# A change to a kernel

A Trainium2 kernel in raw Bass. Each change is traced through the code before it is run; then its result is given, and at the end why.

## The inputs

From the reference program:

~~~python
D_MODEL = 1024
BATCH = 1
SEQ = 512
DEPTH = 2
D_ATTN = 512
ATTN_HEADS = 4
ATTN_QK_DIM = 64
ATTN_V_DIM = 128
Q_BLOCK = 128
REL_BUCKETS = 32
REL_MAX_DISTANCE = 128
SUBLN_EPS = 1e-5
D_HYENA = 512
HYENA_ORDER = 2
HYENA_SHORT_CONV = 3
N_DIRS = 2
FILTER_BANDS = 16
FILTER_EMB = 2 * FILTER_BANDS + 1
FILTER_WIDTH = 64
FAST_DECAY_PCT = 0.3
SLOW_DECAY_PCT = 1.5
DECAY_TARGET = 1e-2
NORM_EPS = 1e-6
FILTER_CH = N_DIRS * HYENA_ORDER * D_HYENA
W_IN_COLS = 4 * D_ATTN + 4 * D_HYENA + 2 * D_MODEL
GDN_HEADS = 4
GDN_DK = 128
GDN_DV = 128
GDN_CHUNK = 64
CONV_K = 4
MLA_HEADS = 8
MLA_Q_LORA = 384
MLA_KV_LORA = 256
MLA_NOPE = 128
MLA_ROPE = 64
MLA_DV = 128
ROPE_THETA = 10000.0
LRU_WIDTH = 512
LRU_BLOCKS = 8
LRU_BW = LRU_WIDTH // LRU_BLOCKS
RG_C = 8.0
RMS_EPS = 1e-6
L2_EPS = 1e-6
GDN_WIDTH = GDN_HEADS * GDN_DV
MLA_WIDTH = MLA_HEADS * MLA_DV
MIX_WIDTH = GDN_WIDTH + MLA_WIDTH + LRU_WIDTH
MLA_QK = MLA_NOPE + MLA_ROPE
IN_WIDTH = sum(IN_SPLITS)
def setup_inputs(seed=0):
    out = dict(first_inputs(seed))
    for name, value in second_inputs(seed + 1).items():
        if name != "x":
            out[name + "_2"] = value
    return out
def setup_inputs(seed=0):
    import zlib
    import numpy as np
    out = dict(_drawn_inputs(seed))
    spreads = {}
    factors = {'conv_b': 6.359,
     'flt_b1': 3.507,
     'flt_b2': 2.712,
     'flt_freq': 8.0,
     'norm_gain_2': 8.0,
     'gdn_out_norm_2': 8.0,
     'mla_q_norm_2': 8.0,
     'mla_kv_norm_2': 8.0,
     'lru_conv_b_2': 4.9,
     'lru_b_r_2': 27.911,
     'lru_b_i_2': 8.0,
     'final_norm_2': 26.775}
    for name, (base, spread) in spreads.items():
        noise = np.random.default_rng([zlib.crc32(name.encode()), seed]).standard_normal(out[name].shape)
        drawn = base * np.exp(spread * noise) if base else spread * noise
        out[name] = __import__('jax').numpy.asarray(drawn.astype(out[name].dtype))
    for name, factor in factors.items():
        out[name] = (out[name] * factor).astype(out[name].dtype)
    return out
~~~

## The kernel

This version passes the check below. Parts that the changes do not touch are left out, as marked.

~~~python
import math
from contextlib import ExitStack
import numpy as np
import concourse.bass as bass
from concourse import mybir
ALU = mybir.AluOpType
ACT = mybir.ActivationFunctionType
AX = mybir.AxisListType
F32 = mybir.dt.float32
F32R = mybir.dt.float32r
P = 128
S = 512
# ... lines 13 to 15 left out
DEPTH = 2
NCONST = 5
H = 4
# ... lines 19 to 22 left out
BUCKETS = 32
# ... lines 24 to 30 left out
MH = 8
QL, KVL = 384, 256
# ... lines 33 to 45 left out
SPLIT = ("u", "q", "k", "v", "za", "zh", "gh", "ga", "lx", "gc", "gba", "lz", "mq", "mkv", "gz", "mz",
# ... lines 47 to 50 left out
    at, n = {}, 0
    for name, k in parts:
        at[name] = n
        n += k
    return at, n
COL_A, NCOL_A = columns([("pre", 8), ("post", 8), ("subln", 1), ("cw", 36), ("cb", 12), ("fb", 8)])
COL_B, NCOL_B = columns([("norm", 8), ("gw", 48), ("gout", 1), ("qn", 3), ("kvn", 2), ("lw", 16), ("lb", 4),
                         ("br", 4), ("bi", 4), ("ap", 4), ("fin", 8)])
CON, NCON = columns([("ident", P), ("incl", P), ("lvl", len(LEVELS) * P), ("neg", P), ("cos", S), ("sin", S),
                     ("t", NT)])
FILTER_OF = (1, 0)
FILTERS_AFTER = {5: (0, (0, 1)), 6: (0, (2, 3)), 9: (1, (0, 1)), 10: (1, (2, 3))}
SPECTRUM_AFTER = 8
BESIDE_HYENA = {
    (0, "ut"): [("q", 0)], (0, "us"): [("q", j) for j in range(1, 4)] + [("k", j) for j in range(4)] + [("v", 0)],
    (0, "iy"): [("v", 1)], (1, "ut"): [],
    (1, "us"): [("v", 2), ("v", 3)] + [("za", j) for j in range(4)] + [("zh", 0), ("zh", 1)],
}
BESIDE_ATTENTION = [[("gh", n)] if n < KT else [("ph", n - KT)] for n in range(H * NT)]
BESIDE_LATENT = [[] for _ in range(MH * NT)]
for _h in range(1, MH):
    BESIDE_LATENT[NT * _h] = [("mz", _h - 1)]
for _h, _n in enumerate((10, 18, 22, 26)):
    BESIDE_LATENT[_n] = [("gz", _h)]
BESIDE_STATE = [[("kn", n)] if n < 4 else [("vv", n - 4)] for n in range(NC_)]
TURN_AT = {1: "vN", 2: "kN"}
BEFORE_HEAD_NORM = [(1,), (2,), (3, 4), (5,), (6, 7)]
def psum_plan():
    jobs = [("ss", "A0")] + [("bias", h, half) for h in range(H) for half in range(2)]
    def transform(kind, l, o):
        return [(kind, l, o, n) for n in range(8)]
    for l in range(DEPTH):
        jobs += [("ss", f"A{l}")] if l else []
        for j in range(12):
            jobs += [("mlp", l, j // 2)] if j in (0, 2, 4) else []
            jobs += [("u", l, j)]
            turn, tbs = FILTERS_AFTER.get(j, (0, ()))
            jobs += [("flt", l, turn, tb, d) for tb in tbs for d in range(DIRS)]
            jobs += transform("fs", l, 0) if j == SPECTRUM_AFTER else []
        for o in range(ORDERS):
            jobs += [("ut", l, o, tb) for tb in range(4)] + [(g, l, j) for g, j in BESIDE_HYENA[o, "ut"]]
            jobs += transform("fs", l, 1) if o == 0 else []
            jobs += transform("us", l, o) + [(g, l, j) for g, j in BESIDE_HYENA[o, "us"]]
            jobs += [("iy", l, o, ct) for ct in range(4)]
            jobs += [(g, l, j) for g, j in BESIDE_HYENA[o, "iy"]] if o == 0 else []
        jobs += [("vt", l, j) for j in range(4)] + [("zh", l, j) for j in range(2, 4)]
        todo = [(h, i) for h in range(H) for i in range(NT)]
        for n, (h, i) in enumerate(todo):
# ... lines 99 to 104 left out
        jobs += [("ga", l, 0), ("o", l, H - 1)]
        for h in range(H):
            jobs += [("ga", l, j) for j in BEFORE_HEAD_NORM[h]] + [("os", l, h)]
        jobs += [("ga", l, j) for j in BEFORE_HEAD_NORM[H]]
        jobs += [(g, l, j) for g in ("pa", "wo") for j in range(KT)] + [("ps", l)]
    for l in range(DEPTH):
        jobs += [("ss", f"B{l}")] + [("lx", l, j) for j in range(4)] + [("gc", l, j) for j in range(4)]
        jobs += [("lg", l, j, gate) for j in range(4) for gate in range(2)]
        jobs += [("gc", l, j) for j in range(4, 8)] + [("gba", l)] + [("gc", l, j) for j in range(8, 12)]
        jobs += [("lz", l, j) for j in range(4)] + [("l2", l, 0), ("mq", l, 0), ("l2", l, 1), ("mq", l, 1), ("mq", l, 2)]
        jobs += [("lb", l, j) for j in range(8)] + [("gN", l)]
        jobs += [("gB", l, h, 1) for h in range(H)] + [("mkv", l, 0)]
        jobs += [("gB", l, h, 0) for h in range(H)] + [("mkv", l, 1), ("mkv", l, 2)]
        jobs += [(g, l, tt) for g in ("kk", "qk") for tt in range(NT)]
        jobs += [("qs", l), ("ks", l)] + [("X0", l, tt) for tt in range(NT)]
        for n in range(1, len(LEVELS)):
            jobs += [("P", l, n, tt) for tt in range(NT)] + ([("qr", l, n - 3)] if n >= 3 else [])
            jobs += [(TURN_AT[n], l, tt) for tt in range(NT)] if n in TURN_AT else []
            jobs += [(g, l, n, tt) for tt in range(NT) for g in (("dXT", "dX") if n < len(LEVELS) - 1 else ("dXT",))]
        jobs += [("qr", l, 3)] + [(g, l, tt) for tt in range(NT) for g in ("w", "u_")]
        for ck in range(NC_):
# ... lines 126 to 135 stand in the diff
        jobs += [("mo", l, MH - 1)]
        jobs += [("mz", l, MH - 1)] + [("wo2", l, j) for j in range(KT)]
    return jobs + [("ss", "F")]
def weight_chunks():
    split, direct = [], []
    per = {"pa": 2, "ph": 2, "qr": 2, "qn": 2, "kn": 2, "vv": 2}
    for job in psum_plan():
        g, l, n = job[0], job[1], job[-1]
        if g == "wo2":
            split += [("wo2a", l, m) for m in {0: (0, 1), 1: ()}.get(n, (n,))]
        if g in SPLIT:
            split.append(job)
        if g in per and n % per[g] == 0:
            direct.append((job, (g, l, n + per[g] - 1)))
    return split, direct
def load_order():
    at = {job: n for n, job in enumerate(psum_plan())}
    split, direct = weight_chunks()
    at.update({("wo2a", l, j): at["wo2", l, 0 if j == 1 else j] - (0.03 if j == 1 else 0.05) for l in range(DEPTH) for j in range(KT)})
    todo = [(-9, "layer", 0), (-7, "transforms", 0), (-6, "bias rows", 0)]
    todo += [(at[split[n - 4]] + 0.1 if n >= 4 else -10 if n < 2 else -8, "split", n) for n in range(len(split))]
    for n in range(len(direct)):
        todo.append((-5 if n < 2 else at[direct[n - 2][1]] + 0.2, "direct", n))
    for l in range(DEPTH):
        todo += [(at["flt", l, 0, 3, 1] + 0.3, "filter weights", l), (at["u", l, 9] + 0.3, "park", l),
                 (at["iy", l, 0, 3] + 0.3, "unpark", l),
                 (at["iy", l, 1, 3] + 0.3, "bias", l), (at["os", l, H - 1] + 0.3, "x in", f"A{l}"),
                 (at["ps", l] + 0.3, "x out", f"A{l}"), (at["mo", l, MH - 1] + 0.4, "x in", f"B{l}")]
        if l:
            todo += [(at["os", l - 1, H - 1] + 0.4, "layer", l), (at["wo2", l - 1, KT - 1] + 0.3, "x out", f"B{l - 1}")]
    todo += [(at["ps", DEPTH - 1] + 0.2, "gate blocks", 0), (at["mo", 0, MH - 1] + 0.3, "gate blocks", 1)]
# ... lines 167 to 169 left out
STEPS = {
# ... lines 171 to 179 left out
    "l2_inv": (DEPTH, 2), "on_inv": (DEPTH,), "z_silu": (DEPTH, 3), "kr_rot": (DEPTH,), "kr": (DEPTH,), "gc_mid": (DEPTH, 12),
# ... lines 181 to 185 left out
    "kr_hi": (DEPTH,), "kr_lo": (DEPTH,), "qr_hi": (DEPTH, MH), "qr_lo": (DEPTH, MH), "mmax": (DEPTH, MH, NT), "mp": (DEPTH, MH, NT), "mixed": (DEPTH, 12),
}
def program(nc, t):
    ctx = ExitStack()
    with ctx:
# ... lines 191 to 207 left out
        small = sb("small", [P, 64])
# ... lines 209 to 289 left out
        qn, kn = view({"qn": rb["lt"]}, "qn", MH, S), view({"kn": rb["XT"]}, "kn", MH, S)
        vn, PT = view({"vn": rb["q"]}, "vn", MH, S), view({"PT": rb["qg"]}, "PT", 2, 4, S)
        ob, pm = view({"ob": rb["Pm"]}, "ob", MH, S), view(rb, "spare", 3, S)
        zm, zg = qn, kn
# ... lines 294 to 304 left out
        qr_parts = typed("qr_parts", rb["Pm"], MH * S).rearrange("p (h s) -> p h s", h=MH)
        rows = typed("rows", rb["spare"], 3 * S)[0:PAIR, :].rearrange("p (n s) -> p n s", n=3)
# ... lines 307 to 318 left out
        EPS6, EPS5, ZERO, EPSL, ONE = (small[:, n:n + 1] for n in range(5))
# ... lines 320 to 350 left out
        def after(name, *index):
            return steps[name], count(name, *index)
# ... lines 353 to 356 left out
        def full(*job):
            return bank_full[PLACE[job][0]], PLACE[job][1]
        def release(*job):
            return bank_read[PLACE[job][0]]
        def read(*job):
            return bank_read[PLACE[job][0]], PLACE[job][1]
        block = ctx.enter_context(nc.Block())
        @block.sync
        def _(sp):
# ... lines 366 to 371 left out
            for kind, n in load_order():
# ... lines 373 to 415 left out
                elif kind == "gate blocks":
                    sp.wait_ge(*(full("mo", n - 1, MH - 1) if n else full("ps", DEPTH - 1)))
                    sp.dma_start(lw[:, :, :, :], t["lru_w"][n]).then_inc(lru_in, 16)
                elif kind == "x in":
# ... lines 420 to 422 left out
                    else:
                        sp.wait_ge(*full("mo", l, MH - 1))
# ... lines 425 to 443 left out
        def _(pe):
# ... lines 445 to 518 left out
            for l in range(DEPTH):
# ... lines 520 to 536 left out
                        mm(ps[:, 0:512], aT[rows_, tb:S:RES],
                           fwo[rows_, :], start=True, stop=True).then_inc(filled("flt", l, o, tb, d), 1)
                def tile(g, j):
                    if g in SPLIT:
                        split_tile(g, l, j)
                        return
                    per, kt, src = {"pa": (2, 4, za), "ph": (2, 4, uc)}[g]
                    ps = take(g, l, j)
                    w = direct_w((g, l, j - j % per), kt)
                    for k in range(kt):
                        ins = mm(ps[:, 0:S], w[:, j % per, k, :], src[:, k, :], start=k == 0, stop=k == kt - 1)
                    ins.then_inc(filled(g, l, j), 1)
                def filter_spectrum(o):
                    if l == 0 and o == 0:
                        pe.wait_ge(dft_in, 32)
                    pe.wait_ge(*after("pq1", l, o, 3))
                    for n, sums in enumerate(FS_SUMS):
                        ps = take("fs", l, o, n)
                        for k, (m, pm_, r) in enumerate(sums):
                            ins = mm(ps[:, 0:512], dft[:, m, :], pq[:, pm_, r, :], start=k == 0, stop=k == len(sums) - 1)
                        ins.then_inc(filled("fs", l, o, n), 1)
# ... lines 558 to 563 stand in the diff
                for j in range(12):
                    if j in (2, 4):
                        network(j // 2)
                    if j == 0:
                        split_pair(("u", l, 0), ("u", l, 1), ph)
                    elif j > 1:
                        split_tile("u", l, j)
                    if j == 5:
                        pe.wait_ge(*after("mlp_sb", l, 2))
                    turn, tbs = FILTERS_AFTER.get(j, (0, ()))
                    if 0 in tbs:
                        pe.wait_ge(delta_in, 64 * l + 32 * (turn + 1))
                    for tb in tbs:
                        filters(turn, tb)
                    if j == SPECTRUM_AFTER:
                        filter_spectrum(0)
                for o in range(ORDERS):
                    if o:
                        pe.wait_ge(*after("z_out", l, 0, 3))
                    else:
                        for j in range(4):
                            pe.wait_ge(*read("u", l, j))
                    for tb in range(4):
                        ps = take("ut", l, o, tb)
                        for ct in range(4):
                            ins = nc.tensor.transpose(ps[:, ct * P:(ct + 1) * P], uc[:, ct, tb:S:RES], ident)
                        ins.then_inc(filled("ut", l, o, tb), 1)
                    for g, j in BESIDE_HYENA[o, "ut"]:
# ... lines 592 to 598 stand in the diff
                    out = [take("iy", l, o, ct) for ct in range(4)]
                    for r in (0, 2, 1, 3):
                        pe.wait_ge(*after("yeo", l, o, (0, 2, 1, 3).index(r)))
                        for ct in range(4):
                            for part in range(2):
                                ins = mm(out[ct][:, r * P:(r + 1) * P], YEO[:, r, part, ct * P:(ct + 1) * P],
                                         idft[:, r, part, :], start=part == 0, stop=part == 1)
                            if r == RES - 1:
                                ins.then_inc(filled("iy", l, o, ct), 1)
                    if o == 0:
                        for g, j in BESIDE_HYENA[o, "iy"]:
                            tile(g, j)
                for h in range(H):
                    ps = take("vt", l, h)
                    pe.wait_ge(*read("v", l, h))
                    for tt in range(NT):
                        ins = nc.tensor.transpose(ps[:, tt * P:(tt + 1) * P], vA[:, h, tt * P:(tt + 1) * P], ident)
                    ins.then_inc(filled("vt", l, h), 1)
                for j in range(2, 4):
                    tile("zh", j)
                def scores(h, i):
                    for cc in range(2):
                        ps = take("s", l, h, i, cc)
                        mm(ps[:, 0:S], qA[64 * cc:64 * cc + 64, h, i * P:(i + 1) * P],
                                    kA[64 * cc:64 * cc + 64, h, :], start=True, stop=True).then_inc(filled("s", l, h, i, cc), 1)
                def turn_w(h, i):
                    ps = take("wt", l, h, i)
                    pe.wait_ge(*after("w", l, h, i))
                    for kb in range(NT):
                        ins = nc.tensor.transpose(ps[:, kb * P:(kb + 1) * P], WW[:, i % 2, kb * P:(kb + 1) * P], ident)
                    ins.then_inc(filled("wt", l, h, i), 1)
# ... lines 630 to 641 stand in the diff
                        scores(*todo[n + 1])
                    if n == KT:
                        pe.wait_ge(*after("zh_used", l, 3))
                    for g, j in BESIDE_ATTENTION[n]:
                        tile(g, j)
                    turn_w(h, i)
                    if i == 0 and h:
                        values(h - 1)
                tile("ga", 0)
                values(H - 1)
                for h in range(H):
                    for j in BEFORE_HEAD_NORM[h]:
                        tile("ga", j)
                    column_sums(("os", l, h), [(tmp[:, h % 2, :], ("o_sq", l, h))])
                for j in BEFORE_HEAD_NORM[H]:
                    tile("ga", j)
                pe.wait_ge(*after("ya", l, H - 1))
                for j in range(KT):
                    tile("pa", j)
                for j in range(KT):
                    split_tile("wo", l, j, parts=None if j else f"M{l}")
                column_sums(("ps", l), [(hs["A0"][:, 0, :], ("post_acc", l))])
            for l in range(DEPTH):
# ... lines 665 to 667 left out
                def tile(g, j=None):
                    if g in SPLIT:
                        split_tile(*((g, l) if j is None else (g, l, j)))
                        return
                    per, kt, src = {"qn": (2, 3, cq), "qr": (2, 3, cq), "kn": (2, 2, ckv)}[g]
                    ps = take(g, l, j)
                    w = direct_w((g, l, j - j % per), kt)
                    for k in range(kt):
                        ins = mm(ps[:, 0:S], w[:, j % per, k, :], src[:, k, :], start=k == 0, stop=k == kt - 1)
                    ins.then_inc(filled(g, l, j), 1)
# ... lines 678 to 680 left out
                def values_tile(h):
                    ps = take("vv", l, h)
                    w = direct_w(("vv", l, h - h % 2), 2)
# ... lines 684 to 687 left out
                    ins.then_inc(filled("vv", l, h), 1)
# ... lines 689 to 813 left out
                for ck in range(NC_):
# ... lines 815 to 824 left out
                    for h in range(H):
                        mm(out[:, h * CH:(h + 1) * CH], st[:, ck % 2, h, :], qg[:, h, ck * CH:(ck + 1) * CH],
                           start=h == 0, stop=False)
                    pe.wait_ge(*read("vn", l, ck))
                    if ck < NC_ - 1:
                        ps = take("su", l, ck)
                        for h in range(H):
                            ins = mm(ps[:, h * P:(h + 1) * P], kg[part, tt, h, :], vnew[part, tt % 2, h, :],
                                     start=True, stop=True)
                        ins.then_inc(filled("su", l, ck), 1)
                    for h in range(H):
                        ins = mm(out[:, h * CH:(h + 1) * CH], vnew[part, tt % 2, h, :], dtm[part, tt, h, part],
                                 start=False, stop=h == H - 1)
                    ins.then_inc(filled("oc", l, ck), 1)
                    for g, j in BESIDE_STATE[ck]:
                        if g == "vv":
                            values_tile(j)
                        else:
                            tile(g, j)
                for h in range(4, MH):
                    tile("kn", h)
# ... lines 846 to 855 stand in the diff
                    ps = take("ms", l, h, i)
                    mm(ps[:, 0:n], qn[:, h, i * P:(i + 1) * P], kn[:, h, 0:n], start=True, stop=False)
                    if i == 0:
                        pe.wait_ge(*after("kr_lo", l))
                        pe.wait_ge(*after("qr_lo", l, h))
                    turned = qr_parts[:, h, i * P:(i + 1) * P].bitcast(F32R)
                    mm(ps[:, 0:n], turned, kr_parts[:, 0, 0:n].bitcast(F32R), start=False, stop=False)
                    mm(ps[:, 0:n], turned, kr_parts[:, 1 + h % 2, 0:n].bitcast(F32R),
                       start=False, stop=True).then_inc(filled("ms", l, h, i), 1)
                def mturn(h, i):
                    ps = take("mt", l, h, i)
                    pe.wait_ge(*after("mp", l, h, i))
                    for kb in range(i + 1):
                        ins = nc.tensor.transpose(ps[:, kb * P:(kb + 1) * P], pm[:, (NT * h + i) % 3, kb * P:(kb + 1) * P], ident)
                    ins.then_inc(filled("mt", l, h, i), 1)
                def mvalues(h):
                    ps = take("mo", l, h)
                    pe.wait_ge(*read("mt", l, h, NT - 1))
                    for kb in range(NT):
                        ins = mm(ps[:, kb * P:S], vn[:, h, kb * P:(kb + 1) * P], PT[:, h % 2, kb, kb * P:S],
                                 start=kb == 0, stop=kb == NT - 1)
                    ins.then_inc(filled("mo", l, h), 1)
                todo = [(h, i) for h in range(MH) for i in range(NT)]
# ... lines 879 to 884 stand in the diff
                    for g, j in BESIDE_LATENT[n]:
                        tile(g, j)
                    mturn(h, i)
                    if i == 0 and h:
                        mvalues(h - 1)
                mvalues(MH - 1)
                tile("mz", MH - 1)
                own = [(oc_hi[:, j, :], oc_rest[:, j, :], ("oc_hi", l, j), ("oc_rest", l, j)) for j in range(4)] + \
                      [(oa_hi[:, j, :], oa_rest[:, j, :], ("oa_hi", l, j), ("oa_rest", l, j)) for j in range(4)]
                def own_half(j):
                    ps = take("wo2", l, j)
                    n = SPLIT_AT["wo2a", l, j]
                    hi, lo = (part[:, n % 2, :].rearrange("p (k n) -> p k n", k=KT) for part in (w_hi, w_lo))
                    pe.wait_ge(hi_done, n + 1)
                    for k, (part, rest, part_made, rest_made) in enumerate(own):
                        if j == 0:
                            pe.wait_ge(*after(*part_made))
                        mm(ps[:, 0:S], hi[:, k, :].bitcast(F32R), part.bitcast(F32R), start=k == 0, stop=False)
                    pe.wait_ge(lo_done, n + 1)
                    for k, (part, rest, part_made, rest_made) in enumerate(own):
                        mm(ps[:, 0:S], lo[:, k, :].bitcast(F32R), part.bitcast(F32R), start=False, stop=False)
                    for k, (part, rest, part_made, rest_made) in enumerate(own):
                        if j == 0:
                            pe.wait_ge(*after(*rest_made))
                        ins = mm(ps[:, 0:S], hi[:, k, :].bitcast(F32R), rest.bitcast(F32R), start=False, stop=False)
                    ins.then_inc(up("wo2_half", l, j), 1)
# ... lines 911 to 918 left out
        def _(act):
            a = nc.scalar.activation
            steps_done = [0]
            def link(ins):
                steps_done[0] += 1
                ins.then_inc(act_step, 1)
                act.wait_ge(act_step, steps_done[0])
# ... lines 926 to 949 left out
            def load_roots():
                link(a(small[:, 60:61], small[:, 4:5], ACT.Sqrt))
# ... lines 952 to 976 left out
            for l in range(DEPTH):
# ... lines 978 to 983 left out
                def keep(g, j):
                    dst = {"q": qA, "k": kA, "v": vA, "gh": PH, "ga": PA}[g]
                    await_split(g, l, j)
                    a(dst[:, j, :], bank(g, l, j)[:, 0:S], ACT.Copy, scale=0.125 if g == "q" else 1.0).then_inc(release(g, l, j), 1)
                    act.wait_ge(*read(g, l, j))
# ... lines 989 to 994 left out
                def decays(turn, tbs):
# ... lines 996 to 998 left out
                    for tb in tbs:
# ... lines 1000 to 1003 left out
                        a(fls[tb % 2][:, 0:2, :], delta, ACT.Exp,
# ... lines 1005 to 1029 left out
                a(small[:, 12:14], small[:, 10:12], ACT.Exp).then_inc(up("lam_exp", l), 1)
# ... lines 1031 to 1040 left out
                def beside(g, j):
# ... lines 1042 to 1045 left out
                    else:
                        keep(g, j)
# ... lines 1048 to 1057 left out
                for o in range(ORDERS):
                    if o == 0:
                        act.wait_ge(*after("pq1", l, 1, 3))
                    for tb in range(4):
                        act.wait_ge(*full("ut", l, o, tb))
                        a(uN[:, tb, :], bank("ut", l, o, tb)[:, :], ACT.Copy).then_inc(release("ut", l, o, tb), 1)
                        act.wait_ge(*read("ut", l, o, tb))
                    for g, j in BESIDE_HYENA[o, "ut"]:
# ... lines 1066 to 1074 left out
                for h in range(H):
                    act.wait_ge(*full("vt", l, h))
                    a(vA[:, h, :], bank("vt", l, h)[:, 0:S], ACT.Copy).then_inc(release("vt", l, h), 1)
# ... lines 1078 to 1080 left out
                def exps(h, i):
                    for cc in range(2):
                        act.wait_ge(*after("lmax", l, h, i, cc))
                        a(LG[:, i % 2, cc, :], LG[:, i % 2, cc, :], ACT.Exp,
                                   bias=small[:, 20 + 2 * (i % 2) + cc:21 + 2 * (i % 2) + cc],
                                   accum_out=small[:, 24 + 2 * (i % 2) + cc:25 + 2 * (i % 2) + cc]).then_inc(up("exp", l, h, i, cc), 1)
# ... lines 1087 to 1099 left out
                for n, (h, i) in enumerate(todo):
                    if n + 1 < len(todo):
                        exps(*todo[n + 1])
                    if n < KT:
                        for g, j in BESIDE_ATTENTION[n]:
                            keep(g, j)
# ... lines 1106 to 1112 left out
                keep("ga", 0)
                keep_values(H - 1)
                for h in range(H):
# ... lines 1116 to 1120 left out
                    for j in BEFORE_HEAD_NORM[h]:
                        keep("ga", j)
# ... lines 1123 to 1125 left out
                for j in BEFORE_HEAD_NORM[H]:
                    keep("ga", j)
# ... lines 1128 to 1143 left out
            for l in range(DEPTH):
# ... lines 1145 to 1150 left out
                def keep(job, dst):
                    if job[0] in SPLIT:
                        await_split(*job)
                    else:
                        act.wait_ge(*full(*job))
                    a(dst, bank(*job)[:, 0:S], ACT.Copy).then_inc(release(*job), 1)
                    act.wait_ge(*read(*job))
# ... lines 1158 to 1178 left out
                link(a(small[:, 32:36], colB[:, l, COL_B["ap"]:COL_B["ap"] + 4], ACT.Abs))
                a(small[:, 36:40], small[:, 32:36], ACT.Exp, scale=-1.0).then_inc(up("lru_y", l), 1)
# ... lines 1181 to 1189 left out
                for j in range(4):
                    act.wait_ge(*after("loga", l, j))
                    a(la[:, j, :], lr[:, j, :], ACT.Exp).then_inc(up("la", l, j), 1)
# ... lines 1193 to 1202 left out
                link(a(tmp4[:, 1, :], tmp4[:, 1, :], ACT.Exp, scale=-1.0))
                a(small[0:H, 44:45], heads4[:, l, 0:1], ACT.Exp).then_inc(up("ga_y", l), 1)
# ... lines 1205 to 1230 left out
                keep(("mq", l, 0), cq[:, 0, :])
# ... lines 1232 to 1234 left out
                a(tmp4[:, 0, :], gates[:, 1, :], ACT.Exp).then_inc(up("exp_gc", l), 1)
                a(gates[:, 3, :], tmp4[:, 1, :], ACT.Exp).then_inc(up("exp_rest", l), 1)
                keep(("mq", l, 1), cq[:, 1, :])
                keep(("mq", l, 2), cq[:, 2, :])
                act.wait_ge(*full("gN", l))
                a(gN[:, :], bank("gN", l)[:, 0:64], ACT.Copy).then_inc(release("gN", l), 1)
                for h in range(H):
                    act.wait_ge(*full("gB", l, h, 1))
                    a(qg[:, h, :], bank("gB", l, h, 1)[:, 0:S], ACT.Exp).then_inc(up("egb", l, h), 1)
                keep(("mkv", l, 0), ckv[:, 0, :])
                for tt in range(NT):
                    act.wait_ge(*read("gB", l, H - 1, 1))
                    a(dtm[:, tt, :, :], dtm[:, tt, :, :], ACT.Exp).then_inc(up("dexp", l, tt), 1)
                keep(("mkv", l, 1), ckv[:, 1, :])
# ... lines 1249 to 1281 left out
                for ck in range(NC_):
                    keep(("qn", l, ck), qn[:, ck, :])
                    act.wait_ge(*full("oc", l, ck))
                    a(oa[:, :, ck * CH:(ck + 1) * CH],
                               bank("oc", l, ck)[:, 0:H * CH].rearrange("p (h i) -> p h i", h=H), ACT.Copy).then_inc(release("oc", l, ck), 1)
                    act.wait_ge(*read("oc", l, ck))
                    for g, j in BESIDE_STATE[ck]:
                        keep((g, l, j), (kn if g == "kn" else vn)[:, j, :])
                for h in range(H):
                    a(onsq[:, h, :], oa[:, h, :], ACT.Square).then_inc(up("on_sq", l, h), 1)
                def turned_hi(h):
                    own = slice(ROPE * (h % 2), ROPE * (h % 2) + ROPE)
                    a(qr_parts[own, h, :].bitcast(F32R), qr[own, h // 2, :], ACT.Copy).then_inc(up("qr_hi", l, h), 1)
                act.wait_ge(*full("qn", l, MH - 1))
                act.wait_ge(*after("kr", l))
                a(kr_parts[:, 0, :].bitcast(F32R), kr, ACT.Copy).then_inc(up("kr_hi", l), 1)
                act.wait_ge(*after("qr_sb", l, 3))
                act.wait_ge(*read("vn", l, NC_ - 1))
                turned_hi(0)
                turned_hi(1)
                for h in range(4, MH):
# ... lines 1303 to 1308 stand in the diff
                        turned_hi(h + 2)
                todo = [(h, i) for h in range(MH) for i in range(NT)]
                msc = float((P + ROPE) ** -0.5)
                def mexps(h, i):
                    n = (i + 1) * P
                    act.wait_ge(*after("mmax", l, h, i))
                    m = (NT * h + i) % 3
                    a(pm[:, m, 0:n], bank("ms", l, h, i)[:, 0:n], ACT.Exp, scale=msc,
                               bias=small[:, 20 + m:21 + m], accum_out=small[:, 24 + m:25 + m]).then_inc(release("ms", l, h, i), 1)
                    act.wait_ge(*read("ms", l, h, i))
                def mkeep(h, i):
                    act.wait_ge(*full("mt", l, h, i))
                    if i == 0 and h >= 2:
                        act.wait_ge(*full("mo", l, h - 2))
                    a(PT[:, h % 2, 0:i + 1, i * P:(i + 1) * P],
                               bank("mt", l, h, i)[:, 0:(i + 1) * P].rearrange("p (k q) -> p k q", k=i + 1), ACT.Copy).then_inc(release("mt", l, h, i), 1)
                    act.wait_ge(*read("mt", l, h, i))
# ... lines 1326 to 1331 stand in the diff
                    if n + 2 < len(todo):
                        mexps(*todo[n + 2])
                    for g, j in BESIDE_LATENT[n]:
                        keep((g, l, j), (zm if g == "mz" else zg)[:, j, :])
                    mkeep(h, i)
                    if i == 0 and h:
                        keep_values(h - 1)
                    if 8 <= n < 12:
                        act.wait_ge(*after("qr_lo", l, MH - 1))
                        a(oc_hi[:, n - 8, :].bitcast(F32R), oc[:, n - 8, :], ACT.Copy).then_inc(up("oc_hi", l, n - 8), 1)
                act.wait_ge(*read("gz", l, H - 1))
                a(zg[:, 0:4, :], zg[:, 0:4, :], ACT.Silu).then_inc(up("z_silu", l, 0), 1)
                a(zm[:, 0:4, :], zm[:, 0:4, :], ACT.Silu).then_inc(up("z_silu", l, 1), 1)
                act.wait_ge(*full("ms", l, MH - 1, NT - 1))
                for h in range(4):
                    act.wait_ge(*after("mixed", l, h))
                    a(oa_hi[:, h, :].bitcast(F32R), oa[:, h, :], ACT.Copy).then_inc(up("oa_hi", l, h), 1)
                keep_values(MH - 1)
                keep(("mz", l, MH - 1), zm[:, MH - 1, :])
                a(zm[:, 4:8, :], zm[:, 4:8, :], ACT.Silu).then_inc(up("z_silu", l, 2), 1)
                parts_hi(f"V{l}", ob, lambda k: after("mixed", l, 4 + k))
            squares("F", lambda k: read("wo2", DEPTH - 1, k))
            root(("ss", "F"), D, EPS6)
        @block.vector
        def _(dve):
            v = nc.vector
            steps_done = [0]
            def link(ins):
                steps_done[0] += 1
                ins.then_inc(dve_step, 1)
                dve.wait_ge(dve_step, steps_done[0])
# ... lines 1363 to 1365 left out
            for n, val in enumerate((1e-6, 1e-5, 0.0, 1.0, 1.0)):
                link(v.memset(small[:, n:n + 1], val))
# ... lines 1368 to 1400 left out
            for l in range(DEPTH):
# ... lines 1402 to 1405 left out
                for n in range(2):
                    v.tensor_tensor_reduce(tmp[:, n, 0:64], lamv[:, 2 * n, :], lamv[:, 2 * n + 1, :], 1.0, 0.0,
                                                    ALU.mult, ALU.add, small[:, 10 + n:11 + n]).then_inc(up("lam_sums", l, n), 1)
# ... lines 1409 to 1478 left out
                link(v.tensor_tensor(small[:, 14:15], small[:, 12:13], small[:, 13:14], ALU.subtract))
                link(v.tensor_scalar(small[:, 15:16], small[:, 14:15], LAM_INIT[l], None, ALU.add))
                link(v.tensor_scalar(small[:, 16:17], ca("subln"), 1.0 - LAM_INIT[l], None, ALU.mult))
# ... lines 1482 to 1534 left out
                def logits(h, i):
                    for cc in range(2):
# ... lines 1537 to 1539 left out
                        v.tensor_tensor_reduce(LG[:, i % 2, cc, :], bank("s", l, h, i, cc)[:, 0:S],
                                                        biasT[:, h, b0:b0 + S], 1.0, -3.0e38, ALU.add, ALU.max,
                                                        small[:, 17 + cc:18 + cc]).then_inc(release("s", l, h, i, cc), 1)
                        dve.wait_ge(*read("s", l, h, i, cc))
                        v.tensor_scalar(small[:, 20 + n:21 + n], small[:, 17 + cc:18 + cc], -1.0, None,
                                                 ALU.mult).then_inc(up("lmax", l, h, i, cc), 1)
                        dve.wait_ge(*after("lmax", l, h, i, cc))
                def weigh(h, i):
# ... lines 1548 to 1550 left out
                    link(v.reciprocal(small[:, 28:30], small[:, n:n + 2]))
                    link(v.tensor_tensor(small[:, 30:31], small[:, 29:30], small[:, 15:16], ALU.mult))
                    link(v.tensor_scalar(LG[:, i % 2, 1, :], LG[:, i % 2, 1, :], small[:, 30:31], None, ALU.mult))
# ... lines 1554 to 1556 left out
                    v.scalar_tensor_tensor(WW[:, i % 2, :], LG[:, i % 2, 0, :], small[:, 28:29],
# ... lines 1558 to 1569 left out
                for h in range(H):
# ... lines 1571 to 1573 left out
                    link(v.scalar_tensor_tensor(oA[:, h, :], oA[:, h, :], small[:, 16:17], rs[:, :], ALU.mult,
# ... lines 1575 to 1606 left out
            for l in range(DEPTH):
# ... lines 1608 to 1635 left out
                log1p_of(small[:, 36:40], small[:, 46:50], small[:, 50:54], small[:, 54:58])
                ap4 = colB[:, l, COL_B["ap"]:COL_B["ap"] + 4]
                link(v.tensor_scalar(small[:, 46:50], ap4, -1.0, 0.0, ALU.mult, ALU.max))
                link(v.tensor_tensor(small[:, 54:58], small[:, 54:58], small[:, 46:50], ALU.add))
                link(v.tensor_scalar(small[:, 54:58], small[:, 54:58], -8.0, None, ALU.mult))
                for j in range(0, 4):
                    conv(j)
                for j in range(4):
                    dve.wait_ge(*read("lg", l, j, 0))
                    v.tensor_scalar(lr[:, j, :], lr[:, j, :], small[:, 54 + j:55 + j], None, ALU.mult).then_inc(up("loga", l, j), 1)
# ... lines 1646 to 1675 left out
                link(v.tensor_scalar(gates[:, 3, :], gates[:, 3, :], small[0:H, 44:45], -1.0, ALU.mult, ALU.mult))
# ... lines 1677 to 1818 left out
                                                            egl[:, h, ck:ck + 1],
                                                            bank("su", l, ck)[:, h * P:(h + 1) * P], ALU.mult, ALU.add)
                            if h == H - 1:
                                ins.then_inc(release("su", l, ck), 1)
                                dve.wait_ge(*read("su", l, ck))
                            else:
                                link(ins)
                def turned_lo(h):
                    own = slice(ROPE * (h % 2), ROPE * (h % 2) + ROPE)
                    other = slice(ROPE * (1 - h % 2), ROPE * (1 - h % 2) + ROPE)
                    dve.wait_ge(*after("qr_hi", l, h))
                    v.tensor_tensor(qr_parts[other, h, :].bitcast(F32R), qr[own, h // 2, :], qr_parts[own, h, :],
                                    ALU.subtract).then_inc(up("qr_lo", l, h), 1)
                dve.wait_ge(*after("kr_hi", l))
                link(v.memset(kr_parts[:, 1:3, :], 0.0))
                link(v.tensor_tensor(kr_parts[0:ROPE, 1, :].bitcast(F32R), kr[0:ROPE, :], kr_parts[0:ROPE, 0, :], ALU.subtract))
                v.tensor_tensor(kr_parts[ROPE:P, 2, :].bitcast(F32R), kr[ROPE:P, :], kr_parts[ROPE:P, 0, :],
                                ALU.subtract).then_inc(up("kr_lo", l), 1)
                for h in range(6):
                    turned_lo(h)
                dve.wait_ge(*read("on", l))
# ... lines 1840 to 1851 stand in the diff
                    dve.wait_ge(*full("ms", l, h, i))
                    ps = bank("ms", l, h, i)
                    link(v.tensor_tensor(ps[:, i * P:(i + 1) * P], ps[:, i * P:(i + 1) * P], neg, ALU.add))
                    link(v.tensor_reduce(small[:, 17:18], ps[:, 0:(i + 1) * P], AX.X, ALU.max))
                    m = (NT * h + i) % 3
                    v.tensor_scalar(small[:, 20 + m:21 + m], small[:, 17:18], -msc, None, ALU.mult).then_inc(up("mmax", l, h, i), 1)
                    dve.wait_ge(*after("mmax", l, h, i))
                def mweigh(h, i):
                    n = (i + 1) * P
                    dve.wait_ge(*read("ms", l, h, i))
                    m = (NT * h + i) % 3
                    link(v.reciprocal(small[:, 28:29], small[:, 24 + m:25 + m]))
                    v.tensor_scalar(pm[:, m, 0:n], pm[:, m, 0:n], small[:, 28:29], None, ALU.mult).then_inc(up("mp", l, h, i), 1)
                    dve.wait_ge(*after("mp", l, h, i))
                mlogits(*todo[0])
                mlogits(*todo[1])
                for n, (h, i) in enumerate(todo):
# ... lines 1869 to 1874 stand in the diff
                                        ALU.subtract).then_inc(up("oc_rest", l, n - 10), 1)
                for j in range(8):
                    dve.wait_ge(*after("z_silu", l, j // 4))
                    if j < 4:
                        dve.wait_ge(*read("nb", l, j))
                        v.tensor_tensor(oa[:, j, :], oa[:, j, :], zg[:, j, :], ALU.mult).then_inc(up("mixed", l, j), 1)
                    else:
                        dve.wait_ge(*read("mo", l, j - 4))
                        v.tensor_tensor(ob[:, j - 4, :], ob[:, j - 4, :], zm[:, j - 4, :], ALU.mult).then_inc(up("mixed", l, j), 1)
                for j in range(4):
                    dve.wait_ge(*after("oa_hi", l, j))
                    v.tensor_tensor(oa_rest[:, j, :].bitcast(F32R), oa[:, j, :], oa_hi[:, j, :],
                                    ALU.subtract).then_inc(up("oa_rest", l, j), 1)
                dve.wait_ge(*after("z_silu", l, 2))
                for j in range(4, MH):
                    dve.wait_ge(*read("mo", l, j))
                    v.tensor_tensor(ob[:, j, :], ob[:, j, :], zm[:, j, :], ALU.mult).then_inc(up("mixed", l, 4 + j), 1)
                lo_odd(f"V{l}", ob)
                dve.wait_ge(x_in, 16 * (DEPTH + l + 1))
                for k in range(KT):
# ... lines 1895 to 1902 left out
        def _(pool):
# ... lines 1904 to 1918 left out
            for n in range(len(split)):
                for l in range(DEPTH):
                    if n == SPLIT_AT["mz", l, 0] + 2:
# ... lines 1922 to 1934 left out
def buckets():
    rel = np.arange(-(S - 1), S)
    nb = BUCKETS // 2
    exact = nb // 2
    n = np.abs(rel)
    nf = np.maximum(n, 1).astype(np.float32)
    large = exact + (np.log(nf / np.float32(exact)) / np.float32(math.log(128 / exact))
                     * np.float32(nb - exact)).astype(np.int32)
    b = np.where(rel > 0, nb, 0) + np.where(n < exact, n, np.minimum(large, nb - 1))
# ... lines 1944 to 1981 left out
def kernel(**inputs):
# ... lines 1983 to 1992 left out
    cut = dict(zip(("gq", "gk", "gv", "gb", "ga", "gz", "mq", "mkv", "mkr", "mz", "lx", "lz"),
# ... lines 1994 to 2000 left out
    uq = x["mla_w_uq_2"].reshape(DEPTH, QL, MH, P + ROPE)
    ukv = x["mla_w_ukv_2"].reshape(DEPTH, KVL, MH, 2 * P)
    whole = {**cut, **{g: first[g] for g in ("q", "k", "v", "za", "u", "zh", "gh")}}
    whole["ga_"] = first["ga"]
    whole.update(pa=x["w_pa"], ph=x["w_ph"], wo=x["w_out"], qn=uq[..., :P].reshape(DEPTH, QL, -1),
                 qr=uq[..., P:].reshape(DEPTH, QL, -1), kn=ukv[..., :P].reshape(DEPTH, KVL, -1),
                 vv=ukv[..., P:].reshape(DEPTH, KVL, -1))
# ... lines 2008 to 2051 left out
    rows = nc.dram_tensor("bias_rows", (H, P, 1024), F32).ap()
# ... lines 2053 to 2057 left out
~~~

## The check

Each version is built for the chip and then run in the instruction-level simulator with its race detector on. The run must end, and the outputs must be finite and agree with the reference within bounds. A version can fail by a data race, a semaphore race, a deadlock, NaN or inf, wrong values, a read of memory that it has not written, or a refusal by the build. The simulator fills memory that was never written with NaN and refuses most reads of bytes that still belong to an earlier tile.

## Change 1, to the kernel above

~~~diff
--- before.py
+++ after.py
@@ -126,10 +126,10 @@
             jobs += [("vn", l, ck), ("qn", l, ck), ("oc", l, ck)] + ([("su", l, ck)] if ck < NC_ - 1 else [])
             jobs += [(g, l, j) for g, j in BESIDE_STATE[ck]]
         jobs += [("kn", l, h) for h in range(4, MH)] + [("on", l)]
-        jobs += [("vv", l, h) for h in range(4, MH)] + [("nb", l, h) for h in range(H)]
+        jobs += [("vv", l, h) for h in range(4, MH)]
         todo = [(h, i) for h in range(MH) for i in range(NT)]
         for n, (h, i) in enumerate(todo):
-            jobs += ([("ms", l, h, i), ("ms", l, *todo[1])] if n == 0 else [])
+            jobs += ([("ms", l, h, i), ("ms", l, *todo[1])] + [("nb", l, j) for j in range(H)] if n == 0 else [])
             jobs += ([("ms", l, *todo[n + 2])] if n + 2 < len(todo) else [])
             jobs += [(g, l, j) for g, j in BESIDE_LATENT[n]]
             jobs += [("mt", l, h, i)] + ([("mo", l, h - 1)] if i == 0 and h else [])
@@ -558,6 +558,7 @@
                 def signal_spectrum(o):
                     for n, (part, r) in enumerate(US_SUMS):
                         ps = take("us", l, o, n)
+                        pe.wait_ge(*read("ut", l, o, r))
                         mm(ps[:, 0:512], dft[:, 4 * part + r, :], uN[:, r, :], start=True,
                            stop=True).then_inc(filled("us", l, o, n), 1)
                 network(0)
@@ -592,7 +593,6 @@
                         tile(g, j)
                     if o == 0:
                         filter_spectrum(1)
-                    pe.wait_ge(*read("ut", l, o, 3))
                     signal_spectrum(o)
                     for g, j in BESIDE_HYENA[o, "us"]:
                         tile(g, j)
@@ -630,12 +630,12 @@
                 def values(h):
                     ps = take("o", l, h)
                     pe.wait_ge(*read("wt", l, h, NT - 1))
+                    pe.wait_ge(*read("vt", l, h))
                     for kb in range(NT):
                         ins = mm(ps[:, 0:S], vA[:, h, kb * P:(kb + 1) * P], WT[:, h % 2, kb, :],
                                  start=kb == 0, stop=kb == NT - 1)
                     ins.then_inc(filled("o", l, h), 1)
                 todo = [(h, i) for h in range(H) for i in range(NT)]
-                pe.wait_ge(*read("vt", l, H - 1))
                 scores(0, 0)
                 for n, (h, i) in enumerate(todo):
                     if n + 1 < len(todo):
@@ -846,10 +846,9 @@
                 row_sums(("on", l), [onsq[:, h, :] for h in range(H)], [("on_sq", l, h) for h in range(H)])
                 for h in range(4, MH):
                     values_tile(h)
-                for h in range(H):
+                def head_norm(h):
                     ps = take("nb", l, h)
-                    if h == 0:
-                        pe.wait_ge(*after("on_inv", l))
+                    pe.wait_ge(*after("on_inv", l))
                     broadcast(ps, h, 0).then_inc(filled("nb", l, h), 1)
                 def mscores(h, i):
                     n = (i + 1) * P
@@ -879,6 +878,8 @@
                 pe.wait_ge(*read("vv", l, MH - 1))
                 mscores(*todo[0])
                 mscores(*todo[1])
+                for h in range(H):
+                    head_norm(h)
                 for n, (h, i) in enumerate(todo):
                     if n + 2 < len(todo):
                         mscores(*todo[n + 2])
@@ -1303,6 +1304,7 @@
                     keep(("kn", l, h), kn[:, h, :])
                     turned_hi(h - 2)
                 row_root(("on", l), row_q, P)
+                link(a(small[:, 60:61], small[:, 4:5], ACT.Exp))
                 for h in range(4, MH):
                     keep(("vv", l, h), vn[:, h, :])
                     if h < 6:
@@ -1326,6 +1328,7 @@
                 def keep_values(h):
                     act.wait_ge(*full("mo", l, h))
                     a(ob[:, h, :], bank("mo", l, h)[:, 0:S], ACT.Copy).then_inc(release("mo", l, h), 1)
+                act.wait_ge(*full("nb", l, H - 1))
                 mexps(*todo[0])
                 mexps(*todo[1])
                 for n, (h, i) in enumerate(todo):
@@ -1840,12 +1843,10 @@
                 link(v.reciprocal(row_q, row_q))
                 link(v.memset(rows_all[:, 0, :], 0.0))
                 pair(0, row_q).then_inc(up("on_inv", l), 1)
-                for h in range(H):
+                def norm_head(h):
                     dve.wait_ge(*full("nb", l, h))
                     v.scalar_tensor_tensor(oa[:, h, :], oa[:, h, :], cb("gout"), bank("nb", l, h)[:, 0:S],
                                            ALU.mult, ALU.mult).then_inc(release("nb", l, h), 1)
-                turned_lo(6)
-                turned_lo(7)
                 todo = [(h, i) for h in range(MH) for i in range(NT)]
                 msc = float((P + ROPE) ** -0.5)
                 def mlogits(h, i):
@@ -1869,6 +1870,10 @@
                     mweigh(h, i)
                     if n + 2 < len(todo):
                         mlogits(*todo[n + 2])
+                    if n < H:
+                        norm_head(n)
+                    if n in (4, 5):
+                        turned_lo(n + 2)
                     if 10 <= n < 14:
                         dve.wait_ge(*after("oc_hi", l, n - 10))
                         v.tensor_tensor(oc_rest[:, n - 10, :].bitcast(F32R), oc[:, n - 10, :], oc_hi[:, n - 10, :],
~~~

### Trace

1. The diff, hunk by hunk.
   - `psum_plan`: the four `nb` jobs move from before the `ms` jobs to after `("ms", l, *todo[1])`. PSUM places of `nb` 0..3 and the first two `ms` change.
   - `signal_spectrum`: a wait `read("ut", l, o, r)` is put before each matmul that reads `uN[:, r, :]`.
   - The single wait `read("ut", l, o, 3)` before it goes.
   - `values`: gains `read("vt", l, h)`; the wait `read("vt", l, H - 1)` before `scores(0, 0)` goes.
   - PE: the `nb` loop becomes `head_norm`, each call waiting for `on_inv`; the four calls come after two `mscores`.
   - ACT: a linked Exp from `small[:, 4:5]` into `small[:, 60:61]`.
   - ACT: `full("nb", l, H - 1)` is awaited before the first `mexps`.
   - DVE: `norm_head` replaces the loop; `turned_lo(6)` and `(7)` leave their place.
   - DVE loop: `norm_head(n)` for n = 0..3, `turned_lo` at n = 4 and 5.

2. Does the plan still match the order of PE takes? The plan at n = 0 gives ms0, ms1, nb0..nb3, ms2, mt0. PE issues `mscores(*todo[0])`, `mscores(*todo[1])`, `head_norm(0..3)`, then `mscores(*todo[2])` and `mturn`. They agree, for both layers. The total number of jobs is unchanged, and `load_order` takes its positions from jobs such as `mo`, `ps`, `wo2` and the split and direct jobs; none lies between the old and new places of `nb`, so the order of loads stays.

3. `us` waits. `US_SUMS` is left out, but each matmul reads only `uN[:, r, :]` of its own `r`. ACT writes `uN[:, tb, :]` with `.then_inc(release("ut", l, o, tb), 1)`, and PE waits for exactly that release with r = tb, at o = 0 and o = 1. First trip, whatever its r: the matching copy is complete. Could the next `uN` be written too early? ACT waits `full("ut", 1, ...)`, and those transposes follow the o = 0 `us` matmuls on PE, whose matmuls complete in program order by the Trainium skill's TensorE page. That leaves no read ahead of its write.

4. Removal of the `vt` wait before `scores(0, 0)`. It also implied that ACT had finished `qA` and `kA`. What orders these now? PE still runs `pe.wait_ge(*read("v", l, h))` for h = 0..3 before the `vt` transposes. `BESIDE_HYENA` puts all `q` and `k` in (0, "ut") and (0, "us"), and `v` 2 and 3 in (1, "us"). ACT's `keep` ends with `act.wait_ge(*read(g, l, j))`, so each q and k copy has completed before ACT issues v 3. The release of v 3 therefore covers `qA` and `kA`.

5. `vA` in `values(h)`. ACT overwrites `vA[:, h, :]` with the transposed values and releases `vt` h; `values(h)` now waits for that same h before its four matmuls. First call: `values(0)` at n = 4; last: `values(3)` after the loop. ACT does its four `vt` copies before any `exps`, so no cycle exists. The last `vt` copies touch PSUM banks of `vt` and `vA`, while DVE `logits(0, 0)` writes `LG` and `small`. The layouts of these buffers are left out, but separate simultaneous use of `vA` and `LG` is required by the attention itself.

6. `nb` broadcast sources. `rows` is typed on `rb["spare"]`, and `pm` is a view of the same `"spare"`. Previously, PE's program order put the broadcasts before the scores that released ACT to write `pm`. With scores 0 and 1 now first, can `mexps(0, 0)` overwrite `pm[:, 0]` while a broadcast reads `rows`? The added `act.wait_ge(*full("nb", l, H - 1))` stands before the first `mexps`. nb3 is the last broadcast, PE matmuls complete in order, and its `then_inc` is on the matmul itself. All four reads are finished before the first Exp writes.

7. Does that ACT wait form a cycle? nb3 needs `on_inv`. DVE reaches it after `turned_lo(0..5)`, which need `qr_hi` 0..5, set by ACT in `turned_hi(0)`, `(1)` and the kn loop (`h - 2` = 2..5), and after `read("on")`, served by ACT's earlier `row_root`. ms0 needs `kr_lo`, `qr_lo` 0 and `read("vv", l, MH - 1)`, all from before. Nothing needs ACT past its new wait.

8. Bank recycling. The code for `PLACE` is left out; with eight banks in rotation, number the jobs on=0, vv4..7=1..4, ms0=5, ms1=6, nb0..3=7..10, ms2=11, mt0=12, ms3=13, mt1=14, ms4=15, mt2=16, ms5=17, mt3=18. nb1..nb3 reuse the banks of on, vv4, vv5, already released by ACT.
   - ms3 reuses ms0's bank, released by `mexps` 0.
   - ms4 (PE n = 2) reuses nb0's: DVE n = 0 releases it after `mlogits` of ms2, issued at PE n = 0.
   - ms5 (PE n = 3) reuses nb2's: DVE n = 2 releases it after `mlogits` of ms4, issued at PE n = 2.
   - mt3 reuses nb3's: DVE n = 3 releases it after ms5, which PE issues ahead of mt3.
   From ms6 on the occupants are as before. Every dependency points to earlier work.

9. `norm_head` on `oa`. It reads `oa` and one PSUM operand and writes SBUF, the same legal instruction as before. Readers of `oa` come later: DVE waits `read("nb", l, j)` before `mixed`, and ACT's `oa_hi` waits for `mixed`. The earlier ACT Square is behind `on`, hence behind `on_inv`.

10. `turned_lo(6)` and `(7)`. Count order of `qr_lo` stays 0..7. Their `qr_hi` come from `turned_hi(h + 2)` at h = 4, 5, before ACT's loop. Their first PE reader is `mscores(6, 0)`, todo index 24, at PE n = 22, with its `qr_lo` wait; DVE writes at n = 4 and 5. ACT at n = 8 waits `after("qr_lo", l, MH - 1)`; DVE n = 5 needs ms7 and `mexps` 5, both before that.

11. Are their bytes overwritten earlier now? `qr_parts` shares `rb["Pm"]` with `ob`. `keep_values(0)` runs at ACT n = 4 and writes head 0's slot, not 6 or 7; slots 6 and 7 follow mo 6 and 7, after the scores of those heads. The source `qr` must survive to DVE n = 5; its view is left out. New writes before that are to `PT`, `pm`, and `zm[:, 0, :]`, that is `qn` head 0. The explicit `qr_lo` wait sits ahead of the `oc_hi` writes, protecting that reuse.

12. The Exp. `small` has 64 columns; 60 is already scratch of `load_roots`; column 4 is ONE, set by memset to 1.0. The result is finite e, and `link` waits for completion. Further use of column 60 is not seen.

13. Weighing: every dropped wait has a printed replacement. The riskiest access is the broadcast from `rows` against `mexps` into `pm`, closed by `act.wait_ge(*full("nb", l, H - 1))`. The remaining doubt is an unseen alias of `qr` or `LG`. The expected result is a pass.

Verdict before the run: it passes the check (chance of passing: 85 in 100).

### Result

The version passed the check.

## Why change 1 passed

A near version read memory that it had not written, or went out of bounds:

~~~text
RuntimeError: Attempt to read data for sbuf tensor rows (id: 36) accessed memory that's potentially conflicting with
  - arena (line 219, 
~~~

From that version to this one:

~~~diff
--- before.py
+++ after.py
@@ -73,6 +73,4 @@
 for _h, _n in enumerate((10, 18, 22, 26)):
     BESIDE_LATENT[_n] = [("gz", _h)]
-for _n in range(H):
-    BESIDE_LATENT[_n] = [("nb", _n)]
 BESIDE_STATE = [[("kn", n)] if n < 4 else [("vv", n - 4)] for n in range(NC_)]
 TURN_AT = {1: "vN", 2: "kN"}
@@ -132,5 +130,5 @@
         todo = [(h, i) for h in range(MH) for i in range(NT)]
         for n, (h, i) in enumerate(todo):
-            jobs += ([("ms", l, h, i), ("ms", l, *todo[1])] if n == 0 else [])
+            jobs += ([("ms", l, h, i), ("ms", l, *todo[1])] + [("nb", l, j) for j in range(H)] if n == 0 else [])
             jobs += ([("ms", l, *todo[n + 2])] if n + 2 < len(todo) else [])
             jobs += [(g, l, j) for g, j in BESIDE_LATENT[n]]
@@ -881,12 +879,11 @@
                 mscores(*todo[0])
                 mscores(*todo[1])
+                for h in range(H):
+                    head_norm(h)
                 for n, (h, i) in enumerate(todo):
                     if n + 2 < len(todo):
                         mscores(*todo[n + 2])
                     for g, j in BESIDE_LATENT[n]:
-                        if g == "nb":
-                            head_norm(j)
-                        else:
-                            tile(g, j)
+                        tile(g, j)
                     mturn(h, i)
                     if i == 0 and h:
@@ -1332,4 +1329,5 @@
                     act.wait_ge(*full("mo", l, h))
                     a(ob[:, h, :], bank("mo", l, h)[:, 0:S], ACT.Copy).then_inc(release("mo", l, h), 1)
+                act.wait_ge(*full("nb", l, H - 1))
                 mexps(*todo[0])
                 mexps(*todo[1])
@@ -1338,6 +1336,5 @@
                         mexps(*todo[n + 2])
                     for g, j in BESIDE_LATENT[n]:
-                        if g != "nb":
-                            keep((g, l, j), (zm if g == "mz" else zg)[:, j, :])
+                        keep((g, l, j), (zm if g == "mz" else zg)[:, j, :])
                     mkeep(h, i)
                     if i == 0 and h:
@@ -1874,7 +1871,6 @@
                     if n + 2 < len(todo):
                         mlogits(*todo[n + 2])
-                    for g, j in BESIDE_LATENT[n]:
-                        if g == "nb":
-                            norm_head(j)
+                    if n < H:
+                        norm_head(n)
                     if n in (4, 5):
                         turned_lo(n + 2)
~~~

The easiest place to break was the memory under the head-norm broadcasts. `rows` is typed on `rb["spare"]`, and `pm` is `view(rb, "spare", 3, S)`, so each Exp in `mexps` writes bytes that `rows` occupies. The first two scores now come before `head_norm(0..3)`, so the old PE order no longer protects the broadcasts. Two things do: all four `head_norm` calls stand before the loop, and ACT issues `act.wait_ge(*full("nb", l, H - 1))` before `mexps(*todo[0])`. Matmuls complete in program order (Trainium skill, TensorE page), so a full nb3 means that all four broadcasts are done.

The near version lacked that wait and called `head_norm(j)` inside the loop, driven by `BESIDE_LATENT[_n] = [("nb", _n)]`. There nb1 follows `mturn(0, 0)` on PE, which waits for `mp` of tile (0, 0), made by `mweigh` after `mexps` has written `pm` slot 0. A broadcast after that Exp is therefore certain on every schedule. Its message names a read of `rows` conflicting with `arena`; it is cut short and does not name `pm`, but the Exp into `pm` is the write that the code puts before nb1. The deciding rule comes from the check: the simulator refuses most reads of bytes that still belong to an earlier tile. The overlap comes from the code.

On a chip. No chip run of this version is shown, and a pass in the simulator leaves that open.

The trace in hindsight. The forecast was right. Step 6 decided it: it found that `rows` and `pm` share `spare` and closed the risk with the ACT wait. Step 7 showed that this wait closes no cycle.

Step 11 is false in "New writes before that are to `PT`, `pm`, and `zm[:, 0, :]`": `keep_values(0)` can also write `ob[:, 0, :]`, and columns of `small` are written. The writes of `norm_head` to `oa` are not new there, since the old loop also ran before `turned_lo(6)`.

Step 8 assumed an eight-bank rotation, since `PLACE` is left out. Its list skipped nb1 (8), whose bank would go to mt2 (16), and ms1 (6), reused by mt1 (14). Steps 5 and 11 left aliases of `LG` and `qr` open. The pass settles these doubts for the simulator only.

To carry over. When reads of a buffer move later on one engine, check which views share its bytes, and that the first write to such a view waits for the last moved read.
